# A change to a kernel

A Trainium2 kernel in Tile. Each change is traced through the code before it is run; then its result is given, and at the end why.

## The inputs

From the reference program:

~~~python
D_MODEL = 1024
BATCH = 1
SEQ = 512
DEPTH = 1
ROPE_THETA = 500000.0
POS_OFFSET_MAX = 4096
MLA_HEADS = 8
MLA_NOPE = 64
MLA_ROPE = 32
MLA_V = 64
Q_LORA = 256
KV_LORA = 128
ATTN_QBLOCK = 128
MOBA_HEADS = 8
MOBA_HD = 64
MOBA_ROT = MOBA_HD // 4
MOBA_BLOCK = 256
MOBA_TOPK = 3
MOBA_QCHUNK = 128
MIX_WIDTH = MLA_HEADS * MLA_V + MOBA_HEADS * MOBA_HD
IN_COLS = Q_LORA + KV_LORA + MLA_ROPE + 3 * MOBA_HEADS * MOBA_HD
N_EXPERTS = 32
MOE_TOPK = 4
D_FF = 1024
SWIGLU_LIMIT = 7.0
SWIGLU_ALPHA = 1.702
MOE_BLOCK = 128
DN_ALPHA = (2.0 * DEPTH) ** 0.25
DN_BETA = (8.0 * DEPTH) ** -0.25
kernel_name = 'hymba_mla_moba_gptoss_deepnorm'
~~~

The reference program's inputs, by name, type and shape:

~~~text
x: float32 [1, 512, 1024]
positions: int32 [1, 512]
w_in: float32 [1, 1024, 1952]
q_a_norm: float32 [1, 256]
w_q_b: float32 [1, 256, 768]
kv_a_norm: float32 [1, 128]
w_kv_b: float32 [1, 128, 1024]
w_o: float32 [1, 1024, 1024]
ln1_g: float32 [1, 1024]
ln1_b: float32 [1, 1024]
w_router: float32 [1, 1024, 32]
b_router: float32 [1, 32]
w_gate: float32 [1, 32, 1024, 1024]
b_gate: float32 [1, 32, 1024]
w_up: float32 [1, 32, 1024, 1024]
b_up: float32 [1, 32, 1024]
w_down: float32 [1, 32, 1024, 1024]
b_down: float32 [1, 32, 1024]
ln2_g: float32 [1, 1024]
ln2_b: float32 [1, 1024]
~~~

## The kernel

This version passes the check below. Parts that the changes do not touch are left out, as marked.

~~~python
import math
from contextlib import ExitStack
import numpy as np
import concourse.bass as bass
import concourse.tile as tile
from concourse import mybir
from concourse._compat import with_exitstack
F32 = mybir.dt.float32
F32R = mybir.dt.float32r
BF16 = mybir.dt.bfloat16
I32 = mybir.dt.int32
AF = mybir.ActivationFunctionType
ALU = mybir.AluOpType
AX = mybir.AxisListType
PSUM = bass.MemoryType.PSUM
DRAM = bass.MemoryType.DRAM
P = 128
T = 512
NT = T // P
D = 1024
KD = D // P
E = 32
FF = 1024
DN_ALPHA = 2.0 ** 0.25
NLARGE = 16
NFIX = 1
NEG = -1.0e30
NBMAX = 64
RANK_OF_STEP = [0, 1]
# ... lines 30 to 32 left out
LARGE = [r < NLARGE for r in RANK_OF_STEP]
_C = {}
def _const_array():
    cols = []
    def put(name, a):
        a = np.asarray(a, np.float32)
        off = sum(c.shape[1] for c in cols)
        _C[name] = (off, a.shape[1])
        cols.append(a)
    p = np.arange(P)
    put("ident", np.eye(P))
    put("iota", np.tile(np.arange(T)[None, :], (P, 1)))
    ia = (500000.0 ** (-np.arange(0, 32, 2) / 32.0)).astype(np.float32)
    ib = (500000.0 ** (-np.arange(0, 16, 2) / 16.0)).astype(np.float32)
    put("invrow", np.tile(np.concatenate([ia, ib])[None, :], (P, 1)))
# ... lines 48 to 55 left out
    put("keyrow", np.tile(key[None, :], (P, 1)))
# ... lines 57 to 64 left out
    put("seqrow", np.tile(seq[None, :], (P, 1)))
    put("iodup", np.tile(np.concatenate([np.arange(64)] * 2 + [np.arange(64, 96)] * 4)[None, :], (P, 1)))
    put("j64", np.tile((64.0 * np.arange(8))[None, :], (P, 1)))
    return np.ascontiguousarray(np.concatenate(cols, 1))
CONST = _const_array()
def _const_bf16():
    import ml_dtypes
    p = np.arange(P)
    a = np.concatenate([np.eye(P), np.where(p[None, :] <= p[:, None], 0.0, NEG), p[:, None] < p[None, :],
                        np.ones((P, P))], 1)
    return np.ascontiguousarray(a.astype(ml_dtypes.bfloat16))
CONSTB = _const_bf16()
@with_exitstack
def kernel_body(ctx: ExitStack, tc: tile.TileContext, a: dict, out: bass.AP, dbg=None):
    nc = tc.nc
    dbg = dbg or {}
    V, S, G, PE = nc.vector, nc.scalar, nc.gpsimd, nc.tensor
    cp = ctx.enter_context(tc.tile_pool(name="cp", bufs=1))
    ring = ctx.enter_context(tc.tile_pool(name="ring", bufs=8))
    dr = ctx.enter_context(tc.tile_pool(name="dr", bufs=1, space=DRAM))
    def rtile(name, dt=F32):
        return ring.tile([P, 4096], dt, tag="ring", name=name)
    NW = CONST.shape[1]
    x1d = dr.tile([T, D], F32, name="x1d")
    hxh, hxl = rtile("hxh", F32R), rtile("hxl", F32R)
    hq, hk, hwk, hwv, hat, hpt = (rtile(n) for n in ("hq", "hk", "hwk", "hwv", "hat", "hpt"))
    def k8(ap):
        return ap.rearrange("p (k t) -> p k t", k=KD)
# ... lines 93 to 101 left out
    cst = cp.tile([P, NW], F32, name="cst")
    def C(name):
        o, n = _C[name]
        return cst[:, o:o + n]
    post = cp.tile([P, NT], I32, name="post")
    gT = cp.tile([P, 3], F32, name="gT")
    cstb = cp.tile([P, 4, P], BF16, name="cstb")
    identb, cmaskb, ustrb, onesb = (cstb[:, i, :] for i in range(4))
    epst = cp.tile([P, 3], F32, name="epst")
    dumm = epst[:, 2:3]
    tokc = cp.tile([P, NT, 2], BF16, name="tokc")
# ... lines 113 to 127 left out
    ident = C("ident")
    V.memset(epst[:, 0:1], 1e-6)
    V.memset(epst[:, 1:2], 1e-5)
    pp = ctx.enter_context(tc.tile_pool(name="pp", bufs=8, space=PSUM))
    def bank(name):
        return pp.tile([P, 512], F32, tag="b", name=name)
    pE = tc.alloc_tile_pool(name="pE", bufs=1, side="right")
    qkT = pE.tile([P, 8, T], F32, name="qkT")
    vmo = pE.tile([P, NT, 512], F32, name="vmo")
    pB = tc.alloc_tile_pool(name="pB", bufs=1)
    def wsplit(src, n, name):
        h = pB.tile([P, 512], F32R, tag="wh", name="h" + name, bufs=3)
        l = pB.tile([P, 512], F32R, tag="wl", name="l" + name, bufs=3)
        S.copy(h[:, 0:n], src)
        V.tensor_tensor(l[:, 0:n], src, h[:, 0:n].bitcast(F32), ALU.subtract)
        return h, l
    def proj_k(ps, k, h, l, n, ts_=range(NT)):
        for t in ts_:
            o = ps[t][:, 0:n]
            tt = slice(t * P, (t + 1) * P)
            PE.matmul(o, xh[:, k, tt], h[:, 0:n], start=(k == 0), stop=False)
            PE.matmul(o, xh[:, k, tt], l[:, 0:n], start=False, stop=False)
            PE.matmul(o, xl[:, k, tt], h[:, 0:n], start=False, stop=(k == KD - 1))
    INV2PI = 1.0 / (2.0 * math.pi)
    MAGIC = 12582912.0
# ... lines 153 to 155 left out
        for dst, sh, off in ((sn, 0.0, 0.0), (cn, 0.25, math.pi / 2)):
# ... lines 157 to 167 left out
    cs = pB.tile([P, 2, NT, 24], F32, name="cs")
    posf = pB.tile([P, NT], F32, name="posf")
    ang = pB.tile([P, NT, 24], F32, name="ang")
    nb0 = pB.tile([P, NT, 24], F32, name="nb0")
    sins = []
    def trig():
        V.tensor_copy(posf, post)
        V.tensor_tensor(ang, posf.unsqueeze(2).to_broadcast([P, NT, 24]),
                        C("invrow").unsqueeze(1).to_broadcast([P, NT, 24]), ALU.mult)
        yield from sincos(ang, nb0, cs[:, 1], cs[:, 0])
        V.tensor_scalar(angT, posb_i, C("invT"), None, ALU.mult)
        yield from sincos(angT, nbT, sinT, cosT)
    angT = hk[:, 512:1024]
    nbT = hk[:, 1024:1536]
    sinT = pB.tile([P, T], F32, name="sinT")
    cosT = pB.tile([P, T], F32, name="cosT")
# ... lines 184 to 194 left out
    class Proj:
        def __init__(self):
            self.pend = []
            self.spl = {}
            self.left = 3 * KD * 2
            self.steps = self.gen()
        def adv(self, n=1):
            for _ in range(n):
                next(self.steps, None)
        def split(self, g):
            if g >= 3 * KD or g in self.spl:
                return
            if g == 2 * KD:
                assert prep_done[0]
                nc.sync.dma_start(wV, a["wB"][2])
            w = (wQ, wK, wV)[g // KD]
            self.spl[g] = wsplit(w[:, g % KD, :], 512, f"s{g}")
# ... lines 212 to 234 left out
        def evac(self, ci, t, ps):
# ... lines 236 to 238 left out
            tok = pB.tile([P, 512], F32, tag="tok", name=f"tok{ci}_{t}", bufs=4)
            S.activation(tok, ps, AF.Copy, scale=0.125 if ci == 0 else 1.0)
            tv = tok.rearrange("p (h d) -> p h d", h=8)
            u = pB.tile([P, 8, 2, 8], F32, tag="ropu", name=f"ru{ci}_{t}")
            w_ = pB.tile([P, 8, 2, 8], F32, tag="ropw", name=f"rw{ci}_{t}")
# ... lines 244 to 251 left out
            def tr():
                pt = bank(f"ptok{ci}_{t}")
                for j in range(4):
                    PE.transpose(pt[:, j * P:(j + 1) * P], tok[:, j * P:(j + 1) * P], ident)
                V.tensor_copy(qkT[:, ci * 4:ci * 4 + 4, t * P:(t + 1) * P],
                              pt.rearrange("p (j q) -> p j q", j=4))
            self.pend.append(tr)
    pj = Proj()
    lat = pB.tile([P, NT, 416], F32, name="lat")
    latT = pB.tile([P, 3, T], F32, name="latT")
    junk = pB.tile([P, 256], BF16, name="junk")
    ss = pB.tile([P, 2, NT], F32, name="ss")
    kro = pB.tile([P, NT, 4, 32], F32, name="kro")
    krt = pB.tile([P, 4, NT, 16], F32, name="krt")
    SC_A = 1.0 / math.sqrt(96.0)
# ... lines 267 to 270 left out
    for dst in sins:
# ... lines 272 to 334 left out
    class Unit:
        count = 0
        def __init__(self, pr, i, pool):
            self.pr, self.i, self.pool = pr, i, pool
            self.n = (i + 1) * P
            self.un = Unit.count
            Unit.count += 1
            self.tg = f"{pr}_{i}"
        def scores(self):
# ... lines 344 to 357 left out
            nmrs = pool.tile([P, 4], F32, tag="nm", name="nm" + tg, bufs=3)
            self.nm, self.rs = nmrs[:, 0:2], nmrs[:, 2:4]
            self.pb = pb0 if self.un % 2 else pool.tile([P, 2, T], F32, tag="pb", name="pb" + tg)
# ... lines 361 to 365 left out
        def norm(self):
            n = self.n
            V.reciprocal(self.rs, self.rs)
            for s in range(2):
                V.tensor_scalar(self.pb[:, s, :n], self.pb[:, s, :n], self.rs[:, s:s + 1], None, ALU.mult)
        def trans(self):
            n, i = self.n, self.i
            self.PT = PTb[self.un % 2]
            for s in range(2):
                pt = bank(f"pt{self.tg}_{s}")
                for j in range(i + 1):
                    PE.transpose(pt[:, j * P:(j + 1) * P], self.pb[:, s, j * P:(j + 1) * P], ident)
                if s == 0:
                    V.tensor_copy(self.PT[:, s, 0:n], pt[:, 0:n])
                else:
                    S.copy(self.PT[:, s, 0:n], pt[:, 0:n])
        def av(self):
            pr, i = self.pr, self.i
            pv = bank("av" + self.tg)
            v, hh = (vml, pr) if pr < 4 else (vmo, pr - 4)
            for j in range(i + 1):
                for s in range(2):
                    c0 = (2 * hh + s) * 64
                    PE.matmul(pv[64 * s:64 * s + 64, 0:P], v[:, j, c0:c0 + 64],
                              self.PT[:, s, j * P:(j + 1) * P], start=(j == 0), stop=(j == i))
            S.copy(attnT[:, pr, i * P:(i + 1) * P], pv[:, 0:P])
            if pr >= 4:
                moba_av[i] += 1
    pipe = [None, None]
    def run_units(units, fill, flush=False):
        for u in units + ([None, None] if flush else []):
            p1, p2_ = pipe
# ... lines 398 to 421 left out
        last = t == NT - 1
# ... lines 423 to 433 left out
    def mix_to(n):
        while mix_pos[0] < n and mix_step():
            pass
    def bfill(u, w):
        if u.pr >= 4 or u.i == 3:
            pj.adv(100)
            while pj.pend:
                pj.pend.pop(0)()
            if u.pr >= 4 and w:
                mix_to(min(3, u.pr - 3))
        else:
            pj.adv(1)
    run_units([Unit(pr, i, pB) for pr, i in seqB], bfill)
    pB.release()
    accp = ctx.enter_context(tc.tile_pool(name="accp", bufs=1))
    acc = accp.tile([P, NT, D], F32, name="acc")
    RT = accp.tile([P, NT, 5, E], BF16, name="RT")
    PG = accp.tile([P, NT, 2 * E], F32, name="PG")
    TTr = accp.tile([P, T], F32R, name="TT")
    TT = TTr.bitcast(F32)
    psel = accp.tile([96, E], BF16, name="psel")
    ordi = accp.tile([1, E], I32, name="ordi")
    nbi = accp.tile([1, 1], I32, name="nbi")
    cnt = accp.tile([P, E + 1], F32, name="cnt")
    rank = accp.tile([P, 1], F32, name="rank")
    capc = accp.tile([P, 1], F32, name="capc")
    nbc = accp.tile([P, 1], F32, name="nbc")
    b3 = accp.tile([96, 2, FF], BF16, name="b3")
    br = accp.tile([P, E], F32, name="br")
    maskd = accp.tile([P, NT, 4, E], BF16, name="maskd")
    pg = accp.tile([P, NT, 4, E], F32, name="pg")
    p2 = tc.alloc_tile_pool(name="p2", bufs=1)
    lng = p2.tile([P, 2, D], F32, name="lng")
    wr = p2.tile([P, KD, E], F32, name="wr")
# ... lines 468 to 471 left out
    def load_acc(t):
        nc.sync.dma_start(acc[:, t, :], a["x"][t * P:(t + 1) * P, :])
# ... lines 474 to 479 left out
    def wload(src, e, name, nchunk=1):
        sv = src[e].rearrange("o (p k) f -> p (o k f)", p=P)
        ts = []
        for h in range(2):
            w = rtile(f"{name}{h}")
            n = 4096 // nchunk
            for c in range(nchunk):
                nc.sync.dma_start(w[:, n * c:n * c + n], sv[:, 4096 * h + n * c:4096 * h + n * c + n])
            ts.append(w.rearrange("p (k f) -> p k f", k=4))
        return ts
    e0 = bass.ds(0, 1)
    early = [wload(a["w_gate"], e0, "wg0"), wload(a["w_up"], e0, "wu0")]
    def bias_prep(i):
        bs = bst[i]
        S.copy(b3[:, i], bs)
        V.tensor_tensor(bs[32:64], bs[32:64], b3[32:64, i], ALU.subtract)
        V.tensor_tensor(bs[64:96], bs[64:96], b3[64:96, i], ALU.subtract)
        yield
        S.copy(b3[32:64, i], bs[32:64])
        S.copy(b3[64:96, i], bs[64:96])
        yield
        V.tensor_tensor(bs[64:96], bs[64:96], b3[64:96, i], ALU.subtract)
        S.copy(b3[64:96, i], bs[64:96])
        yield
    def layer_norm(z, dst, gb, t, pool):
        st = pool.tile([P, 2, 6], F32, tag="lnst", name=f"lnst{t}", bufs=2)
        mv = pool.tile([P, 2], F32, tag="lnmv", name=f"lnmv{t}", bufs=2)
        nb = pool.tile([P, 1], F32, tag="lnnb", name=f"lnnb{t}", bufs=2)
# ... lines 508 to 521 left out
    iota = C("iota")
    def gen_ln(t):
        while t not in mix_done:
            yield
        z = acc[:, t, :]
        x1 = p2.tile([P, D], F32, tag="x1", name=f"x1_{t}")
# ... lines 528 to 531 left out
        x1T = p2.tile([P, KD, P], F32, tag="x1T", name=f"x1T{t}")
# ... lines 533 to 545 left out
        ls = p2.tile([P, P], F32, tag="ls", name=f"ls{t}")
        V.tensor_copy(ls, pl[:, 0:P])
        S.activation(z, x1, AF.Copy, scale=DN_ALPHA)
# ... lines 549 to 551 left out
        lg = p2.tile([P, E], F32, tag="lg", name=f"lg{t}")
# ... lines 553 to 556 left out
        mx = p2.tile([P, 8], F32, tag="mx8", name=f"mx8{t}")
        mi = p2.tile([P, 8], mybir.dt.uint32, tag="mi8", name=f"mi8{t}")
        tv = p2.tile([P, 4], F32, tag="tv", name=f"tv{t}")
        tsn = p2.tile([P, 2], F32, tag="ts", name=f"ts{t}")
        ts, nv0 = tsn[:, 0:1], tsn[:, 1:2]
        mif = p2.tile([P, 4], F32, tag="mif", name=f"mif{t}")
        eq = p2.tile([P, 4, E], F32, tag="eq", name=f"eq{t}")
# ... lines 564 to 586 left out
    def chain(*gs):
        for g in gs:
            yield from g
    lnq = chain(gen_ln(0), gen_ln(1), gen_ln(2), gen_ln(3))
    bq = chain(bias_prep(0), bias_prep(1))
    def cfill(u, w):
# ... lines 593 to 607 left out
        if u.i == 3 and q >= 4:
            next(lnq, None)
    run_units([Unit(pr, i, p2) for i in range(1, NT) for pr in range(4, 8)], cfill, True)
    S.activation(dumm, epst[:, 0:1], AF.Sqrt)
    if "attnT" in dbg:
        nc.sync.dma_start(dbg["attnT"], attnT)
    mix_to(KD * NT)
    early.append(wload(a["w_down"], e0, "wd0"))
    tk = C("tokid")
    G.tensor_copy(tokc[:, :, 0], tk[:, 0:NT])
    G.tensor_copy(tokc[:, :, 1], tk[:, NT:])
    G.tensor_copy(RT[:, :, 0, :], tk[:, 0:NT].unsqueeze(2).to_broadcast([P, NT, E]))
    G.tensor_copy(RT[:, :, 1, :], tk[:, NT:].unsqueeze(2).to_broadcast([P, NT, E]))
    for _ in lnq:
        pass
    p2.release()
    pE.release()
    p3 = ctx.enter_context(tc.tile_pool(name="p3", bufs=1))
    def ps_gu(name):
        return bank(name)
    def ps_tr(name):
        return bank(name).rearrange("p (a b) -> p a b", a=4)
    def ps_cb(name):
        return [bank(f"{name}c{c}") for c in range(2)]
    bd3 = p3.tile([96, D], F32R, name="bd3")
    Y = [p3.tile([P, 2, 512], F32R, name=f"Y{i}") for i in range(2)]
    Z = [p3.tile([P, 4, 256], F32R, name=f"Z{i}") for i in range(2)]
    ip = p3.tile([P, 2], F32, name="ip")
    iz = p3.tile([P, 4], F32, name="iz")
    Yo = [z_.rearrange("p a b -> p (a b)").rearrange("p (a b) -> p a b", a=2) for z_ in Z]
    ipo = iz[:, 0:2]
    def bdown_load():
        bds = []
        for h, tag in enumerate(("g512", "sg")):
            b = p3.tile([P, 512], F32, tag=tag, name=f"bds{h}")[0:96]
            for r in range(3):
                nc.sync.dma_start(b[32 * r:32 * r + 32], a["b_down"][:, 512 * h:512 * h + 512])
            bds.append(b)
        return bds
    def bdown_prep(bds):
        for h in range(2):
            hs = slice(512 * h, 512 * h + 512)
            S.copy(bd3[:, hs], bds[h])
            V.tensor_tensor(bd3[32:64, hs], bds[h][32:64], bd3[32:64, hs].bitcast(F32), ALU.subtract)
    def route_oh(n, posc, large):
        No = 256 if large else 128
        oh = p3.tile([P, NT, 256], BF16, tag="oh", name=f"oh{n}")
        V.tensor_tensor(oh[:, :, 0:No], C("iodup")[:, 0:No].unsqueeze(1).to_broadcast([P, NT, No]),
                        posc.to_broadcast([P, NT, No]), ALU.is_equal)
        return oh
    def route_tiles(n):
        xs = p3.tile([P, 2, 8], F32, tag="xs", name=f"xs{n}", bufs=3)
        ix = p3.tile([P, 2], F32, tag="ix", name=f"ix{n}", bufs=4)
        gt = p3.tile([P, 2], F32, tag="gt", name=f"gt{n}", bufs=4)
        ii = p3.tile([96, 1], I32, tag="ii", name=f"ii{n}", bufs=3)
        return xs, ix, gt, ii
    def route_mm(px, oh, rhs_t, large, n):
        for c in range(2 if large else 1):
            for t in range(NT):
                PE.matmul(px[:, 8 * c:8 * c + n], oh[:, t, 128 * c:128 * c + 128], rhs_t(t),
                          start=(t == 0), stop=(t == NT - 1))
    def gather(n, ii, ix, large):
        Cn = 96 if large else 64
        V.tensor_copy(ii[0:64], ix[0:64, 0:1])
        if large:
            V.tensor_copy(ii[64:96], ix[64:96, 1:2])
        xg = p3.tile([96, D], F32, tag="xg", name=f"xg{n}")
        G.indirect_dma_start(out=xg[0:Cn], out_offset=None, in_=x1d,
                             in_offset=bass.IndirectOffsetOnAxis(ap=ii[0:Cn], axis=0))
        return xg
    def route(n, oh, rhs_t, large):
        px = ps_tr(f"px{n}").rearrange("p a b -> p (a b)")
        route_mm(px, oh, rhs_t, large, 5)
        nx = 2 if large else 1
        xs, ix, gt, ii = route_tiles(n)
        V.tensor_copy(xs[:, 0:nx, 0:5], px[:, 0:16].rearrange("p (a b) -> p a b", a=2)[:, 0:nx, 0:5])
        V.tensor_tensor(ix[:, 0:nx], xs[:, 0:nx, 0], xs[:, 0:nx, 1], ALU.add)
        V.tensor_reduce(gt[:, 0:nx], xs[:, 0:nx, 2:5], AX.X, ALU.add)
        return gather(n, ii, ix, large), ix, gt
    def load_x(n, xg, large):
        Cn = 96 if large else 64
        xgT = p3.tile([P, KD, 96], F32, tag="xgT", name=f"xgT{n}", bufs=2)
        xv = xg.rearrange("n (p k) -> n k p", k=KD)
        for h in range(2):
            pt = ps_tr(f"pxg{n}{h}")
            for j in range(4):
                PE.transpose(pt[:, j, 0:Cn], xv[0:Cn, 4 * h + j, :], ident[0:Cn, 0:Cn])
            S.copy(xgT[:, 4 * h:4 * h + 4, 0:Cn], pt[:, :, 0:Cn])
        return xgT
    def mat64(ps, xt, w, sel, brow, rot=0, ks=range(KD)):
        for k in ks:
            for c in range(2):
                hf = c ^ rot
                PE.matmul(ps[64 * c:64 * c + 64, :], xt[:, k, 0:64], w[k // 4][:, k % 4, hf * 512:(hf + 1) * 512],
                          start=(k == 0), stop=(k == KD - 1 and brow is None))
        if brow is not None and ks[-1] == KD - 1:
            for c in range(2):
                PE.matmul(ps[64 * c:64 * c + 64, :], sel.to_broadcast([96, 64]), brow[:, c * 512:(c + 1) * 512],
                          start=False, stop=True)
    def mat32(o, xt, w, sel, brow, ks=range(KD)):
        for k in ks:
            for c in range(4):
                PE.matmul(o[32 * c:32 * c + 32, :], xt[:, k, 64:96], w[k // 4][:, k % 4, c * 256:(c + 1) * 256],
                          start=(k == 0), stop=False)
        if ks[-1] == KD - 1:
            for c in range(4):
                PE.matmul(o[32 * c:32 * c + 32, :], sel.to_broadcast([96, 32]), brow[:, c * 256:(c + 1) * 256],
                          start=False, stop=True)
    def matd32(ps, ht, wd, lam):
        for k in range(KD):
            for c in range(4):
                q = (c - lam) % 4
                PE.matmul(ps[32 * c:32 * c + 32, 0:256], ht[:, k, :], wd[k // 4][:, k % 4, q * 256:(q + 1) * 256],
                          start=(k == 0), stop=(k == KD - 1))
    def swi_g1(n, pgt, N):
        g = p3.tile([P, N], F32, tag=f"g{N}", name=f"g{n}")
        sg = p3.tile([P, 512], F32, tag="sg", name=f"sg{n}")[:, 0:N]
        V.tensor_scalar(g, pgt, 7.0, None, ALU.min)
        S.activation(sg, g, AF.Sigmoid, scale=1.702)
        return g, sg
    def swi_g2(g, sg):
        V.tensor_tensor(g, g, sg, ALU.mult)
    def swi_u(n, g, pup, N):
        u = p3.tile([P, 512], F32, tag="sg", name=f"u{n}") if N == 512 else \
            p3.tile([P, N], F32, tag=f"u{N}", name=f"u{n}")
        V.tensor_scalar(u, pup, 7.0, -7.0, ALU.min, ALU.max)
        V.scalar_tensor_tensor(u, u, 1.0, g, ALU.add, ALU.mult)
        return u
    class Combine:
        def __init__(self, pair, grp, t, first):
            self.pair, self.grp, self.t, self.first = pair, grp, t, first
        def prep(self):
            ts_ = slice(self.t * P, (self.t + 1) * P)
            self.ohp = p3.tile([P, 2, P], F32R, tag="ohp", name=f"ohp{self.pair}_{self.t}")
            for c in range(2):
                V.tensor_scalar(self.ohp[:, c, :], iota[:, ts_], ip[:, c:c + 1], None, ALU.is_equal)
            if self.grp is not None:
                self.ohz = p3.tile([P, 4, P], F32R, tag="ohz", name=f"ohz{self.pair}_{self.t}")
                for q in range(4):
                    V.tensor_scalar(self.ohz[:, q, :], iota[:, ts_], iz[:, q:q + 1], None, ALU.is_equal)
        def mm(self):
            ts_ = slice(self.t * P, (self.t + 1) * P)
            self.cb = cb = ps_cb(f"cb{self.pair}_{self.t}")
            if self.first:
                for c in range(2):
                    PE.matmul(cb[c], TTr[0:96, ts_], bd3[:, c * 512:(c + 1) * 512], start=True, stop=False)
            for c in range(2):
                for pi in range(2):
                    PE.matmul(cb[c], self.ohp[:, c, :], Y[pi][:, c, :],
                              start=(not self.first and pi == 0), stop=(self.grp is None and pi == 1))
            if self.grp is not None:
                for q in range(4):
                    for pi in range(2):
                        PE.matmul(cb[q // 2][:, (q % 2) * 256:(q % 2 + 1) * 256], self.ohz[:, q, :],
                                  Z[pi][:, q, :], start=False, stop=(pi == 1 and q % 2 == 1))
        def add(self):
            for c in range(2):
                av = acc[:, self.t, c * 512:(c + 1) * 512]
                V.tensor_tensor(av, av, self.cb[c], ALU.add)
    def combine_single(n, t):
        cb = ps_cb(f"cs{n}_{t}")
        ts_ = slice(t * P, (t + 1) * P)
        ohp = p3.tile([P, 2, P], F32R, tag="ohp", name=f"ohs{n}_{t}", bufs=1)
        for c in range(2):
            V.tensor_scalar(ohp[:, c, :], iota[:, ts_], ipo[:, c:c + 1], None, ALU.is_equal)
        for c in range(2):
            r = slice(64 * c, 64 * c + 64)
            for pi in range(2):
                PE.matmul(cb[c], ohp[r, c, :], Yo[pi][r, c, :], start=(pi == 0), stop=(pi == 1))
        for c in range(2):
            av = acc[:, t, c * 512:(c + 1) * 512]
            V.tensor_tensor(av, av, cb[c], ALU.add)
    def emit_y(pd, ix, gt, par, Yt, ipt):
        for c in range(2):
            r = slice(64 * c, 64 * c + 64)
            hf = c ^ par
            S.activation(Yt[0][r, hf, :], pd[r], AF.Copy, scale=gt[r, 0:1])
            V.scalar_tensor_tensor(Yt[1][r, hf, :], pd[r], gt[r, 0:1], Yt[0][r, hf, :].bitcast(F32),
                                   ALU.mult, ALU.subtract)
            V.tensor_copy(ipt[r, hf:hf + 1], ix[r, 0:1])
    def transpose_h(n, h):
        hT = p3.tile([P, KD, 64], F32, tag="hT", name=f"hT{n}")
        pt = ps_tr(f"pht{n}")
        for j in range(4):
            PE.transpose(pt[:, j, :], h[:, j * P:(j + 1) * P], ident)
        S.copy(hT.rearrange("p (c j) n -> p c j n", c=2), pt.rearrange("p j (c n) -> p c j n", c=2))
        return hT
    nop2 = lambda: None
    def step_small(n, par, xt, sel, wg, wu, wd, ix, gt, cbs, pre=nop2, mid=nop2):
        if cbs:
            cbs[0].prep()
        pre()
        pg_ = ps_gu(f"pg{n}")
        mat64(pg_, xt, wg, sel, b3[:, 0, :])
        g, sg = swi_g1(n, pg_, 512)
        mid()
        if cbs:
            cbs[0].mm()
            cbs[1].prep()
            cbs[0].add()
            cbs[1].mm()
        swi_g2(g, sg)
        if cbs:
            cbs[2].prep()
            cbs[1].add()
        pu_ = ps_gu(f"pu{n}")
        mat64(pu_, xt, wu, sel, b3[:, 1, :])
        h = swi_u(n, g, pu_, 512)
        if cbs:
            cbs[2].mm()
            cbs[3].prep()
        hT = transpose_h(n, h)
        if cbs:
            cbs[2].add()
            cbs[3].mm()
            cbs[3].add()
        pd = ps_gu(f"pd{n}")
        mat64(pd, hT, wd, None, None, par)
        emit_y(pd, ix, gt, par, Y, ip)
    def step_large(n, par, lam, xt, sel, wg, wu, wd, ix, gt, pre, mid, mid2):
        pre()
        pg_ = ps_gu(f"pg{n}")
        pgz = ps_gu(f"pgz{n}")
        mat64(pg_, xt, wg, sel, b3[:, 0, :], ks=range(0, 4))
        mat32(pgz[:, 0:256], xt, wg, sel, b3[:, 0, :], range(0, 4))
        mat64(pg_, xt, wg, sel, b3[:, 0, :], ks=range(4, KD))
        g, sg = swi_g1(n, pg_, 512)
        mat32(pgz[:, 0:256], xt, wg, sel, b3[:, 0, :], range(4, KD))
        swi_g2(g, sg)
        mid()
        gz, sgz = swi_g1(f"z{n}", pgz[:, 0:256], 256)
        pu_ = ps_gu(f"pu{n}")
        mat64(pu_, xt, wu, sel, b3[:, 1, :])
        swi_g2(gz, sgz)
        h = swi_u(n, g, pu_, 512)
        puz = ps_gu(f"puz{n}")
        mat32(puz[:, 0:256], xt, wu, sel, b3[:, 1, :], range(0, 4))
        hT = transpose_h(n, h)
        mat32(puz[:, 0:256], xt, wu, sel, b3[:, 1, :], range(4, KD))
        mid2()
        h32 = swi_u(f"z{n}", gz, puz[:, 0:256], 256)
        pd = ps_gu(f"pd{n}")
        mat64(pd, hT, wd, None, None, par, range(0, 5))
        hT3 = p3.tile([P, KD, 32], F32, tag="hT3", name=f"hT3{n}")
        pt = ps_tr(f"pht3{n}")
        for j in range(2):
            PE.transpose(pt[:, j, :], h32[:, j * P:(j + 1) * P], ident)
        S.copy(hT3.rearrange("p (q j) n -> p q j n", j=2),
               pt[:, 0:2, :].rearrange("p j (q n) -> p q j n", n=32))
        mat64(pd, hT, wd, None, None, par, range(5, KD))
        emit_y(pd, ix, gt, par, Y, ip)
        pd2 = ps_gu(f"pd2{n}")
        matd32(pd2, hT3, wd, lam)
        for c in range(4):
            r = slice(32 * c, 32 * c + 32)
            q = (c - lam) % 4
            S.activation(Z[0][r, q, :], pd2[r, 0:256], AF.Copy, scale=gt[r, 1:2])
            V.scalar_tensor_tensor(Z[1][r, q, :], pd2[r, 0:256], gt[r, 1:2], Z[0][r, q, :].bitcast(F32),
                                   ALU.mult, ALU.subtract)
            V.tensor_copy(iz[r, q:q + 1], ix[r, 1:2])
    def ov_mat(ps, xt, src, es, sel, brow):
        sv = src[es].rearrange("o (p k) f -> p (o k f)", p=P)
        w = [outb.rearrange("p (k f) -> p k f", k=4)] * 2
        for h in range(2):
            nc.sync.dma_start(outb, sv[:, 4096 * h:4096 * h + 4096])
            mat64(ps, xt, w, sel, brow, ks=range(4 * h, 4 * h + 4))
    def overflow(nv):
        tbd = dr.tile([NBMAX, P, 10], F32, name="tbd")
        ob = tailbuf[:, 2048:4096]
        tb = ob[:, 0:NBMAX * 10].rearrange("p (b f) -> p b f", f=10)
        ind = ob[:, 1024:1024 + NBMAX]
        t2 = ob[:, 1152:1152 + NBMAX]
        cum = ob[:, 1280:1281]
        cue = ob[:, 1281:1282]
        nb_ = ob[0:32, 1284:1285]
        us = ob[0:32, 1408:1536].rearrange("p (a e) -> p a e", a=4)
        on = ob[0:32, 1700:1700 + P]
        bi = iota[:, 0:NBMAX]
        V.memset(on, 1.0)
        V.memset(tb, 0.0)
        V.tensor_copy(us, ustrb[0:32, 0:32].unsqueeze(1).to_broadcast([32, 4, 32]))
        px = ps_tr("ovc").rearrange("p a b -> p (a b)")
        PE.matmul(px[:, 0:1], us.rearrange("p a e -> p (a e)"), nbc[0:32], start=True, stop=True)
        V.tensor_copy(cum, px[:, 0:1])
        V.tensor_tensor(cue, cum, nbc, ALU.add)
# ... lines 893 to 895 left out
        V.tensor_copy(tb[0:96, :, 8], ind[0:96])
        V.tensor_scalar(t2, bi, cum, 64.0, ALU.subtract, ALU.mult)
        V.tensor_scalar(t2, t2, capc, None, ALU.add)
        V.tensor_tensor(t2, t2, ind, ALU.mult)
        ps = ps_tr("ovs").rearrange("p a b -> p (a b)")
        PE.matmul(ps[:, 0:NBMAX], on, t2[0:32], start=True, stop=True)
        st_ = ob[:, 1600:1600 + NBMAX]
        V.tensor_copy(st_, ps[:, 0:NBMAX])
        V.tensor_scalar(t2, ind, C("eid"), None, ALU.mult)
        pe_ = ps_tr("ove").rearrange("p a b -> p (a b)")
        PE.matmul(pe_[:, 0:NBMAX], on, t2[0:32], start=True, stop=True)
        V.tensor_copy(tb[:, :, 9], pe_[:, 0:NBMAX])
        for t in range(NT):
            pa = ps_gu(f"ova{t}")
            PE.matmul(pa[:, 0:NBMAX], TT[96:128, t * P:(t + 1) * P], ind[96:128], start=True, stop=True)
            V.tensor_tensor(tb[:, :, t], pa[:, 0:NBMAX], st_, ALU.subtract)
            for r in (0, 64):
                pb_ = ps_gu(f"ovb{t}{r}")
                PE.matmul(pb_[:, 0:NBMAX], TT[r:r + 32, t * P:(t + 1) * P], ind[r:r + 32], start=True, stop=True)
                if r == 0:
                    V.tensor_copy(tb[:, :, 4 + t], pb_[:, 0:NBMAX])
                else:
                    V.tensor_tensor(tb[:, :, 4 + t], tb[:, :, 4 + t], pb_[:, 0:NBMAX], ALU.add)
        nc.sync.dma_start(tbd.rearrange("b p f -> p b f"), tb)
        with tc.For_i(0, nv, 1) as i:
            row = p3.tile([P, 10], F32, name="ovrow")
            nc.sync.dma_start(row, tbd[bass.ds(i, 1)].rearrange("o p f -> p (o f)"))
            ei = p3.tile([1, 1], I32, name="ovei")
            V.tensor_copy(ei, row[0:1, 9:10])
            e = nc.sync.value_load(ei, min_val=0, max_val=E - 1)
            es = bass.ds(e, 1)
            sel = p3.tile([96, 1], BF16, name="ovsel")
            V.tensor_copy(sel, row[0:96, 8:9])
            rt = p3.tile([P, NT, 5], BF16, name="ovrt")
            gr_ = p3.tile([P, NT], F32, name="ovgr")
            V.tensor_copy(rt[:, :, 0], RT[:, :, 0, 0])
            V.tensor_copy(rt[:, :, 1], RT[:, :, 1, 0])
            V.tensor_copy(rt[:, :, 2], row[:, 4:8])
            V.tensor_tensor(gr_, row[:, 4:8], rt[:, :, 2], ALU.subtract)
            V.tensor_copy(rt[:, :, 3], gr_)
            V.tensor_tensor(gr_, gr_, rt[:, :, 3], ALU.subtract)
            V.tensor_copy(rt[:, :, 4], gr_)
            xg, ix, gt = route(100, route_oh(100, row[:, 0:NT].unsqueeze(2), False), lambda t: rt[:, t, :], False)
            xt = load_x(100, xg, False)
            pg_ = ps_gu("ovpg")
            ov_mat(pg_, xt, a["w_gate"], es, sel, b3[:, 0, :])
            g, sg = swi_g1(100, pg_, 512)
            swi_g2(g, sg)
            pu_ = ps_gu("ovpu")
            ov_mat(pu_, xt, a["w_up"], es, sel, b3[:, 1, :])
            hT = transpose_h(100, swi_u(100, g, pu_, 512))
            pd = ps_gu("ovpd")
            ov_mat(pd, hT, a["w_down"], es, None, None)
            emit_y(pd, ix, gt, 0, Yo, ipo)
            for t in range(NT):
                combine_single(100, t)
    def lstep(s):
        e = nc.sync.value_load(ordi[0:1, s:s + 1], min_val=0, max_val=E - 1)
        es = bass.ds(e, 1)
        return (wload(a["w_gate"], es, f"wg{s}"), wload(a["w_up"], es, f"wu{s}"),
                wload(a["w_down"], es, f"wd{s}", 2 if s == E - 1 else 1))
    def roh(s):
        return route_oh(s, PG[:, :, s:s + 1], LARGE[s])
    def rstep(s, oh):
        return route(s, oh, lambda t: RT[:, t, :, s], LARGE[s])
    lam_of, nl = {}, 0
    for s in range(E):
# ... lines 963 to 965 left out
    px0 = bank("px0")
    route_mm(px0, oh0, lambda t: tokc[:, t, :], True, 2)
    xs0, ix0, gt0, ii0 = route_tiles(0)
    V.tensor_reduce(ix0, px0[:, 0:16].rearrange("p (a b) -> p a b", a=2)[:, :, 0:2], AX.X, ALU.add)
    xg0 = gather(0, ii0, ix0, True)
    bds = bdown_load()
    scr = p3.tile([P, 256], F32, tag="u256", name="scr")
    scr_off = [0]
    def sct(n, rows=P):
        o = scr_off[0]
        scr_off[0] += n
        return scr[0:rows, o:o + n]
# ... lines 978 to 984 left out
    for t in range(NT):
        PE.transpose(ptt[:, t * P:(t + 1) * P], pg[:, t].rearrange("p a e -> p (a e)"), ident)
    V.tensor_copy(cnt, pc[:, 0:E + 1])
    krow = sct(E)
# ... lines 989 to 996 left out
    pcol = sct(E, E)
    V.tensor_scalar(pcol, C("seqrow")[0:E], rank[0:E], None, ALU.is_equal)
    po = bank("po")
    PE.matmul(po[0:1, 0:E], C("eid")[0:E, :], pcol, start=True, stop=True)
    V.tensor_scalar(psel, C("seqrow")[0:96], rank[0:96], None, ALU.is_equal)
    V.tensor_scalar(pbk, C("seqblk"), rank, None, ALU.is_equal)
    V.tensor_copy(ordi, po[0:1, 0:E])
    V.tensor_tensor(TTr[64:96], ptt[64:96], TT[64:96], ALU.subtract)
    xts = {0: load_x(0, xg0, True)}
    ppg = bank("ppg").rearrange("p (t c) -> p t c", t=NT)[:, :, 0:2 * E]
    for t in range(NT):
        PE.matmul(ppg[:, t, :], TT[:, t * P:(t + 1) * P], pbk, start=True, stop=True)
    V.tensor_copy(PG, ppg)
    gs = PG[:, :, E:2 * E]
    gr = p3.tile([P, NT, E], F32, tag="g256", name="gr")
    V.tensor_copy(RT[:, :, 2, :], gs)
    V.tensor_tensor(gr, gs, RT[:, :, 2, :], ALU.subtract)
    V.tensor_copy(RT[:, :, 3, :], gr)
    V.tensor_tensor(gr, gr, RT[:, :, 3, :], ALU.subtract)
    V.tensor_copy(RT[:, :, 4, :], gr)
    bdown_prep(bds)
    oh1 = roh(1)
    def late_prep():
        pxg = bank("pxg0")
        route_mm(pxg, oh0, lambda t: RT[:, t, 2:5, 0], True, 3)
        V.tensor_reduce(gt0, pxg[:, 0:16].rearrange("p (a b) -> p a b", a=2)[:, :, 0:3], AX.X, ALU.add)
        V.tensor_scalar(capc, rank, float(NLARGE), 32.0, ALU.is_lt, ALU.mult)
        V.tensor_scalar(capc, capc, 64.0, None, ALU.add)
        ov = sct(1)
        V.tensor_tensor(ov, cnt[:, E:E + 1], capc, ALU.subtract)
        nbj = sct(8)
        V.tensor_scalar(nbj, C("j64"), ov, None, ALU.is_lt)
        V.tensor_reduce(nbc, nbj, AX.X, ALU.add)
        nbb = sct(1, E).bitcast(BF16)[:, 0:1]
        V.tensor_copy(nbb, nbc[0:E])
        pn = bank("pn")
        PE.matmul(pn[0:1, 0:1], nbb, onesb[0:E, 0:1], start=True, stop=True)
        V.tensor_copy(nbi, pn[0:1, 0:1])
    routed = {0: (xg0, ix0, gt0)}
    weights = {0: early}
    queue = []
    grp_ready = []
    ohs = {}
    def tail_setup():
        nc.sync.dma_start(gb2[:, 0, :], a["ln2_g"].partition_broadcast(P))
        nc.sync.dma_start(gb2[:, 1, :], a["ln2_b"].partition_broadcast(P))
    for s in range(E):
        if s + 1 < E:
            weights[s + 1] = lstep(s + 1)
        if s == E - 1:
            tailbuf, outb = rtile("tailbuf"), rtile("outb")
            gb2 = tailbuf[:, 0:2048].rearrange("p (a d) -> p a d", a=2)
            tail_setup()
            nv = nc.values_load(nbi[0:1, 0:1], min_val=0, max_val=NBMAX)
            with tc.If(nv > 0):
                overflow(nv)
        wg, wu, wd = weights.pop(s)
        xg, ix, gt = routed.pop(s)
        def ld(s=s):
            if s + 1 < E:
                xts[s + 1] = load_x(s + 1, routed[s + 1][0], LARGE[s + 1])
            if s + 2 < E:
                routed[s + 2] = rstep(s + 2, ohs.pop(s + 2))
        def oh_(s=s):
            if s + 2 < E:
                ohs[s + 2] = roh(s + 2)
        lam = lam_of.get(s)
        args = (xts.pop(s), psel[:, s:s + 1], wg, wu, wd, ix, gt)
        if s == 0:
            def mid0():
                routed[1] = rstep(1, oh1)
                oh_()
                late_prep()
            step_large(s, 0, 0, *args, nop2, mid0, ld)
        elif lam is None:
            step_small(s, s % 2, *args, queue, oh_, ld)
            queue = []
        else:
            assert not queue
            step_large(s, s % 2, lam % 4, *args, oh_, ld, nop2)
        if lam is not None and (lam % 4 == 3 or lam == NLARGE - 1):
            grp_ready.append(lam // 4)
        if s % 2 == 1:
            g_ = grp_ready.pop(0) if grp_ready else None
            queue = [Combine(s // 2, g_, t, s == 1) for t in range(NT)]
        if "step" in dbg and s + 1 == dbg["step"]:
            break
    assert all(q_.grp is None for q_ in queue)
    pz = {}
    def acc_to_psum(t):
        pz[t] = ps_cb(f"cbz{t}")
        for c in range(2):
            PE.matmul(pz[t][c], ident, acc[:, t, c * 512:(c + 1) * 512], start=True, stop=False)
    def finish(t):
        q_ = queue[t]
        for c in range(2):
            for pi in range(2):
                PE.matmul(pz[t][c], q_.ohp[:, c, :], Y[pi][:, c, :], start=False, stop=(pi == 1))
    def ln2(t):
        z = pz[t]
        st = p3.tile([P, 2, 6], F32, tag="lnst", name=f"lnst2{t}", bufs=2)
        mv = p3.tile([P, 2], F32, tag="lnmv", name=f"lnmv2{t}", bufs=2)
        nb = p3.tile([P, 2], F32, tag="lnnb", name=f"lnnb2{t}", bufs=2)
        o = outb[:, t * D:(t + 1) * D]
        for h in range(2):
            V.bn_stats(st[:, h, :], z[h])
        V.bn_aggr(mv, st)
        S.activation(nb[:, 0:1], mv[:, 1:2], AF.Sqrt, scale=1.0, bias=epst[:, 1:2])
        V.reciprocal(nb[:, 0:1], nb[:, 0:1])
        V.tensor_scalar(nb[:, 1:2], mv[:, 0:1], nb[:, 0:1], -1.0, ALU.mult, ALU.mult)
        return z, nb, o
    def ln2_apply(t, z, nb, o):
        for h in range(2):
            hs = slice(512 * h, 512 * h + 512)
            S.activation(o[:, hs], z[h], AF.Identity, scale=nb[:, 0:1], bias=nb[:, 1:2])
            G.tensor_tensor(o[:, hs], o[:, hs], gb2[:, 0, hs], ALU.mult)
            V.tensor_tensor(o[:, hs], o[:, hs], gb2[:, 1, hs], ALU.add)
            nc.sync.dma_start(out[t * P:(t + 1) * P, hs], o[:, hs])
    if "step" in dbg:
        return
    S.activation(dumm, epst[:, 0:1], AF.Sqrt)
    queue[0].prep()
    acc_to_psum(0)
    acc_to_psum(1)
    prev = None
    for t in range(NT):
        finish(t)
        if t + 2 < NT:
            acc_to_psum(t + 2)
        if t + 1 < NT:
            queue[t + 1].prep()
        cur = (t,) + ln2(t)
        if prev is not None:
            ln2_apply(*prev)
        prev = cur
    ln2_apply(*prev)
def host_arrays(x, positions, w_in, q_a_norm, w_q_b, kv_a_norm, w_kv_b, w_o, ln1_g, ln1_b,
                w_router, b_router, w_gate, b_gate, w_up, b_up, w_down, b_down, ln2_g, ln2_b):
    f = np.ascontiguousarray
    x2 = np.asarray(x)[0]
    wi = np.asarray(w_in)[0].reshape(KD, P, 1952).transpose(1, 0, 2)
    wq = np.asarray(w_q_b)[0].reshape(2, P, 8, 96).transpose(1, 0, 2, 3)
    rope = wq[..., 64:]
    wqb = np.concatenate([wq[..., :64], rope, rope[..., 16:], rope[..., :16]], -1).reshape(P, 2, 1024)
    wkv = np.asarray(w_kv_b)[0].reshape(P, 8, 128)
    wkvb = np.concatenate([wkv[..., :64].reshape(P, 512), wkv[..., 64:].reshape(P, 512)], -1)
    pos = np.asarray(positions)[0]
    return {
        "x": f(x2),
        "xT": f(x2.T.reshape(KD, P, T).transpose(1, 0, 2)),
        "positions": f(pos[None, :]),
        "pos_tok": f(pos.reshape(NT, P).T),
        "consts": CONST,
        "constb": CONSTB.reshape(P, 4, P),
        "wA": f(wi[:, :, 0:416]),
        "wB": f(np.stack([wi[:, :, 416 + 512 * i:416 + 512 * (i + 1)] for i in range(3)])),
        "gT": f(np.concatenate([np.asarray(q_a_norm)[0].reshape(2, P).T, np.asarray(kv_a_norm)[0].reshape(1, P).T], 1)),
        "wqb": f(wqb),
        "wkvb": f(wkvb),
        "w_o": f(np.asarray(w_o)[0].reshape(KD, P, D).transpose(1, 0, 2).reshape(P, KD * D)),
        "ln1_g": f(np.asarray(ln1_g)), "ln1_b": f(np.asarray(ln1_b)),
        "ln2_g": f(np.asarray(ln2_g)), "ln2_b": f(np.asarray(ln2_b)),
        "w_router": f(np.asarray(w_router)[0].reshape(KD, P, E).transpose(1, 0, 2)),
        "b_router": f(np.asarray(b_router)),
        "w_gate": f(np.asarray(w_gate)[0]), "b_gate": f(np.asarray(b_gate)[0]),
        "w_up": f(np.asarray(w_up)[0]), "b_up": f(np.asarray(b_up)[0]),
        "w_down": f(np.asarray(w_down)[0].reshape(E, KD, P, D).transpose(0, 2, 1, 3).reshape(E, FF, D)),
        "b_down": f(np.asarray(b_down)[0]),
    }
def kernel(**inputs):
# ... lines 1167 to 1169 left out
    arrs = host_arrays(**{k: np.asarray(v) for k, v in inputs.items()})
    nc = _bacc.Bacc("TRN2", target_bir_lowering=False, num_devices=1)
    aps = {k: nc.dram_tensor(k, v.shape, mybir.dt.from_np(v.dtype), kind="ExternalInput").ap()
           for k, v in arrs.items()}
    o = nc.dram_tensor("out_0_dram", (T, D), F32, kind="ExternalOutput").ap()
# ... lines 1175 to 1179 left out
~~~

## The check

Each version is built for the chip and then run in the instruction-level simulator with its race detector on. The run must end, and the outputs must be finite and agree with the reference within bounds. A version can fail by a data race, a semaphore race, a deadlock, NaN or inf, wrong values, a read of memory that it has not written, or a refusal by the build. The simulator fills memory that was never written with NaN and refuses most reads of bytes that still belong to an earlier tile. Tile gives a tile its slot at its first write; tiles of one tag take their slots in the order in which the code first writes them, while other ready work may be reordered; a deadlock over slots is found when the kernel is built.

## Change 1, to the kernel above

~~~diff
--- before.py
+++ after.py
@@ -666,16 +666,17 @@
             for t in range(NT):
                 PE.matmul(px[:, 8 * c:8 * c + n], oh[:, t, 128 * c:128 * c + 128], rhs_t(t),
                           start=(t == 0), stop=(t == NT - 1))
-    def gather(n, ii, ix, large):
+    def gather(n, ii, ix, large, xg=None):
         Cn = 96 if large else 64
         V.tensor_copy(ii[0:64], ix[0:64, 0:1])
         if large:
             V.tensor_copy(ii[64:96], ix[64:96, 1:2])
-        xg = p3.tile([96, D], F32, tag="xg", name=f"xg{n}")
+        if xg is None:
+            xg = p3.tile([P, D], F32, tag="xg", name=f"xg{n}")
         G.indirect_dma_start(out=xg[0:Cn], out_offset=None, in_=x1d,
                              in_offset=bass.IndirectOffsetOnAxis(ap=ii[0:Cn], axis=0))
         return xg
-    def route(n, oh, rhs_t, large):
+    def route(n, oh, rhs_t, large, dst=None):
         px = ps_tr(f"px{n}").rearrange("p a b -> p (a b)")
         route_mm(px, oh, rhs_t, large, 5)
         nx = 2 if large else 1
@@ -683,7 +684,7 @@
         V.tensor_copy(xs[:, 0:nx, 0:5], px[:, 0:16].rearrange("p (a b) -> p a b", a=2)[:, 0:nx, 0:5])
         V.tensor_tensor(ix[:, 0:nx], xs[:, 0:nx, 0], xs[:, 0:nx, 1], ALU.add)
         V.tensor_reduce(gt[:, 0:nx], xs[:, 0:nx, 2:5], AX.X, ALU.add)
-        return gather(n, ii, ix, large), ix, gt
+        return gather(n, ii, ix, large, dst), ix, gt
     def load_x(n, xg, large):
         Cn = 96 if large else 64
         xgT = p3.tile([P, KD, 96], F32, tag="xgT", name=f"xgT{n}", bufs=2)
@@ -793,19 +794,19 @@
         S.copy(hT.rearrange("p (c j) n -> p c j n", c=2), pt.rearrange("p j (c n) -> p c j n", c=2))
         return hT
     nop2 = lambda: None
-    def step_small(n, par, xt, sel, wg, wu, wd, ix, gt, cbs, pre=nop2, mid=nop2):
+    def step_small(n, par, xt, sel, wg, wu, wd, ix, gt, cbs, pre=nop2, mid=nop2, last=False):
         if cbs:
             cbs[0].prep()
         pre()
         pg_ = ps_gu(f"pg{n}")
         mat64(pg_, xt, wg, sel, b3[:, 0, :])
         g, sg = swi_g1(n, pg_, 512)
-        mid()
         if cbs:
             cbs[0].mm()
             cbs[1].prep()
             cbs[0].add()
             cbs[1].mm()
+        mid()
         swi_g2(g, sg)
         if cbs:
             cbs[2].prep()
@@ -823,7 +824,14 @@
             cbs[3].add()
         pd = ps_gu(f"pd{n}")
         mat64(pd, hT, wd, None, None, par)
-        emit_y(pd, ix, gt, par, Y, ip)
+        if last:
+            Yl = p3.tile([P, 2, 512], F32, tag="xg", name="Yl")
+            emit_last(pd, ix, gt, par, Yl)
+            for c in range(2):
+                V.tensor_copy(ip[64 * c:64 * c + 64, c:c + 1], ix[64 * c:64 * c + 64, 0:1])
+            return Yl
+        else:
+            emit_y(pd, ix, gt, par, Y, ip)
     def step_large(n, par, lam, xt, sel, wg, wu, wd, ix, gt, pre, mid, mid2):
         pre()
         pg_ = ps_gu(f"pg{n}")
@@ -935,7 +943,8 @@
             V.tensor_copy(rt[:, :, 3], gr_)
             V.tensor_tensor(gr_, gr_, rt[:, :, 3], ALU.subtract)
             V.tensor_copy(rt[:, :, 4], gr_)
-            xg, ix, gt = route(100, route_oh(100, row[:, 0:NT].unsqueeze(2), False), lambda t: rt[:, t, :], False)
+            xg, ix, gt = route(100, route_oh(100, row[:, 0:NT].unsqueeze(2), False), lambda t: rt[:, t, :], False,
+                               ob[:, 0:D])
             xt = load_x(100, xg, False)
             pg_ = ps_gu("ovpg")
             ov_mat(pg_, xt, a["w_gate"], es, sel, b3[:, 0, :])
@@ -1032,6 +1041,103 @@
         pn = bank("pn")
         PE.matmul(pn[0:1, 0:1], nbb, onesb[0:E, 0:1], start=True, stop=True)
         V.tensor_copy(nbi, pn[0:1, 0:1])
+    def emit_last(pd, ix, gt, par, Yl):
+        for c in range(2):
+            r = slice(64 * c, 64 * c + 64)
+            hf = c ^ par
+            if c and par:
+                V.tensor_scalar(Yl[r, hf, :], pd[r], gt[r, 0:1], None, ALU.mult)
+            else:
+                S.activation(Yl[r, hf, :], pd[r], AF.Copy, scale=gt[r, 0:1])
+    def step_last(Yl, xt, sel, wg, wu, wd, ix, gt):
+        n = E - 1
+        ohl = [p3.tile([P, 2, P], F32, tag="ohp", name="ohl0")]
+        ohl += [ohl_[:, 2 * i:2 * i + 2, :] for ohl_ in
+                (p3.tile([P, 4, P], F32, tag="ohz", name="ohl1"),) for i in range(2)]
+        ohl.append(p3.tile([P, 2, P], F32, tag="u256", name="ohl3"))
+        for c in range(2):
+            r = slice(64 * c, 64 * c + 64)
+            V.tensor_copy(ip[r, 1 - c:2 - c], ix[r, 0:1])
+        pg_ = ps_gu(f"pg{n}")
+        mat64(pg_, xt, wg, sel, b3[:, 0, :])
+        g, sg = swi_g1(n, pg_, 512)
+        S.activation(dumm, epst[:, 0:1], AF.Sqrt)
+        for t in range(NT):
+            for c in range(2):
+                V.tensor_scalar(ohl[t][:, c, :], iota[:, t * P:(t + 1) * P], ip[:, c:c + 1], None, ALU.is_equal)
+        swi_g2(g, sg)
+        pu_ = ps_gu(f"pu{n}")
+        mat64(pu_, xt, wu, sel, b3[:, 1, :])
+        h = swi_u(n, g, pu_, 512)
+        pz = {}
+        def acc_to_psum(t):
+            pz[t] = ps_cb(f"cbz{t}")
+            for c in range(2):
+                PE.matmul(pz[t][c], ident, acc[:, t, c * 512:(c + 1) * 512], start=True, stop=False)
+        def finish(t):
+            for c in range(2):
+                PE.matmul(pz[t][c], ohl[t][:, c, :], Yl[:, c, :], start=False, stop=True)
+        acc_to_psum(0)
+        hT = transpose_h(n, h)
+        acc_to_psum(1)
+        acc_to_psum(2)
+        pd = ps_gu(f"pd{n}")
+        mat64(pd, hT, wd, None, None, 1)
+        emit_last(pd, ix, gt, 1, Yl)
+        mvs, post_ = {}, []
+        def stats(t):
+            st = p3.tile([P, 2, 6], F32, tag="lnst", name=f"lnst2{t}", bufs=2)
+            mv = p3.tile([P, 2], F32, tag="lnmv", name=f"lnmv2{t}", bufs=2)
+            nb = p3.tile([P, 2], F32, tag="lnnb", name=f"lnnb2{t}", bufs=2)
+            for hh in range(2):
+                V.bn_stats(st[:, hh, :], pz[t][hh])
+            V.bn_aggr(mv, st)
+            S.activation(nb[:, 0:1], mv[:, 1:2], AF.Sqrt, scale=1.0, bias=epst[:, 1:2])
+            mvs[t] = mv, nb
+        def apply(t):
+            mv, nb = mvs[t]
+            z = pz[t]
+            V.reciprocal(nb[:, 0:1], nb[:, 0:1])
+            if modes[t] != "AA":
+                V.scalar_tensor_tensor(nb[:, 1:2], mv[:, 0:1], -1.0, nb[:, 0:1], ALU.mult, ALU.mult)
+            for hh in range(2):
+                hs = slice(512 * hh, 512 * hh + 512)
+                o = outb[:, t * D + 512 * hh:t * D + 512 * hh + 512]
+                gg, bb = gb2[:, 0, hs], gb2[:, 1, hs]
+                ov = out[t * P:(t + 1) * P, hs]
+                if modes[t][hh] == "A":
+                    V.scalar_tensor_tensor(o, z[hh], mv[:, 0:1], gg, ALU.subtract, ALU.mult)
+                    V.scalar_tensor_tensor(o, o, nb[:, 0:1], bb, ALU.mult, ALU.add)
+                    nc.sync.dma_start(ov, o)
+                    continue
+                S.activation(o, z[hh], AF.Identity, scale=nb[:, 0:1], bias=nb[:, 1:2])
+                G.tensor_tensor(o, o, gg, ALU.mult)
+                if modes[t][hh] == "C":
+                    G.tensor_tensor(o, o, bb, ALU.add)
+                    nc.sync.dma_start(ov, o)
+                else:
+                    def add(o=o, bb=bb, ov=ov):
+                        V.tensor_tensor(o, o, bb, ALU.add)
+                        nc.sync.dma_start(ov, o)
+                    post_.append(add)
+        modes = ("CB", "CB", "AB", "AA")
+        finish(0)
+        finish(1)
+        acc_to_psum(3)
+        finish(2)
+        finish(3)
+        stats(0)
+        stats(1)
+        apply(0)
+        stats(2)
+        apply(1)
+        while post_:
+            post_.pop(0)()
+        stats(3)
+        apply(2)
+        while post_:
+            post_.pop(0)()
+        apply(3)
     routed = {0: (xg0, ix0, gt0)}
     weights = {0: early}
     queue = []
@@ -1068,8 +1174,10 @@
                 oh_()
                 late_prep()
             step_large(s, 0, 0, *args, nop2, mid0, ld)
+        elif s == E - 1:
+            step_last(Yl, *args)
         elif lam is None:
-            step_small(s, s % 2, *args, queue, oh_, ld)
+            Yl = step_small(s, s % 2, *args, queue, oh_, ld, s == E - 2)
             queue = []
         else:
             assert not queue
@@ -1081,55 +1189,8 @@
             queue = [Combine(s // 2, g_, t, s == 1) for t in range(NT)]
         if "step" in dbg and s + 1 == dbg["step"]:
             break
-    assert all(q_.grp is None for q_ in queue)
-    pz = {}
-    def acc_to_psum(t):
-        pz[t] = ps_cb(f"cbz{t}")
-        for c in range(2):
-            PE.matmul(pz[t][c], ident, acc[:, t, c * 512:(c + 1) * 512], start=True, stop=False)
-    def finish(t):
-        q_ = queue[t]
-        for c in range(2):
-            for pi in range(2):
-                PE.matmul(pz[t][c], q_.ohp[:, c, :], Y[pi][:, c, :], start=False, stop=(pi == 1))
-    def ln2(t):
-        z = pz[t]
-        st = p3.tile([P, 2, 6], F32, tag="lnst", name=f"lnst2{t}", bufs=2)
-        mv = p3.tile([P, 2], F32, tag="lnmv", name=f"lnmv2{t}", bufs=2)
-        nb = p3.tile([P, 2], F32, tag="lnnb", name=f"lnnb2{t}", bufs=2)
-        o = outb[:, t * D:(t + 1) * D]
-        for h in range(2):
-            V.bn_stats(st[:, h, :], z[h])
-        V.bn_aggr(mv, st)
-        S.activation(nb[:, 0:1], mv[:, 1:2], AF.Sqrt, scale=1.0, bias=epst[:, 1:2])
-        V.reciprocal(nb[:, 0:1], nb[:, 0:1])
-        V.tensor_scalar(nb[:, 1:2], mv[:, 0:1], nb[:, 0:1], -1.0, ALU.mult, ALU.mult)
-        return z, nb, o
-    def ln2_apply(t, z, nb, o):
-        for h in range(2):
-            hs = slice(512 * h, 512 * h + 512)
-            S.activation(o[:, hs], z[h], AF.Identity, scale=nb[:, 0:1], bias=nb[:, 1:2])
-            G.tensor_tensor(o[:, hs], o[:, hs], gb2[:, 0, hs], ALU.mult)
-            V.tensor_tensor(o[:, hs], o[:, hs], gb2[:, 1, hs], ALU.add)
-            nc.sync.dma_start(out[t * P:(t + 1) * P, hs], o[:, hs])
     if "step" in dbg:
         return
-    S.activation(dumm, epst[:, 0:1], AF.Sqrt)
-    queue[0].prep()
-    acc_to_psum(0)
-    acc_to_psum(1)
-    prev = None
-    for t in range(NT):
-        finish(t)
-        if t + 2 < NT:
-            acc_to_psum(t + 2)
-        if t + 1 < NT:
-            queue[t + 1].prep()
-        cur = (t,) + ln2(t)
-        if prev is not None:
-            ln2_apply(*prev)
-        prev = cur
-    ln2_apply(*prev)
 def host_arrays(x, positions, w_in, q_a_norm, w_q_b, kv_a_norm, w_kv_b, w_o, ln1_g, ln1_b,
                 w_router, b_router, w_gate, b_gate, w_up, b_up, w_down, b_down, ln2_g, ln2_b):
     f = np.ascontiguousarray
~~~

### Trace

1. The hunks, in order.
 - `gather`/`route`: optional destination; the tag "xg" tile grows from [96, D] to [P, D].
 - `step_small`: `mid()` moves behind `cbs[1].mm()`; new flag `last`, which puts `Yl` under tag "xg" and writes `ip` itself.
 - `overflow`: the gather lands in `ob[:, 0:D]`.
 - New `emit_last` and `step_last`: tags "ohp", "ohz", "u256", "lnst", "lnmv", "lnnb", PSUM tag "b".
 - Main loop: s=31 goes to `step_last`, s=30 passes `last=True`.
 - The old tail (`queue[t]`, `finish`, `ln2`, `ln2_apply`) is removed.

2. Names and arguments. `args` is (xt, sel, wg, wu, wd, ix, gt), which matches `step_last(Yl, xt, sel, wg, wu, wd, ix, gt)`. For s=30 the call gives n, par, seven args, cbs=queue, pre=`oh_`, mid=`ld`, last=True. `emit_last` is a local defined before the loop. `gb2` and `outb` are assigned at the top of s=31. `Yl` is None for earlier small steps and is the tile after s=30; s=31 does not run `step_small`, so it is not overwritten.

3. Is step 30 small, and step 31 not large? `assert not queue` in the large branch forbids a large step after an odd one, so s=30 is small. The old `assert all(q_.grp is None ...)` held in the passing version, so s=31 completed no large group. RANK_OF_STEP is partly left out, but sixteen large steps limited to 0 and the odd steps fit 0, 1, 3, ..., 29. So `step_last` with 64 rows only suits s=31, and the last Z group is consumed by the queue in step 30.

4. Slot of "xg" (one buffer). At s=29 `ld` runs `load_x(30)` and then `rstep(31)`, whose gather fills xg31. At s=30 `ld` runs `load_x(31)`, the last reader of xg31; `s + 2 < E` is false, so no further gather. `Yl` is first written in `emit_last` after `mat64(pd, ...)`, later in code. The release of xg31 waits only for earlier PE transposes, so no cycle. Both shapes are 4096 bytes per partition.

5. Would overflow at s=31 ask for "xg" while `Yl` lives? It passes `ob[:, 0:D]`, so `if xg is None` is false and no tile is requested. `ob[:, 0:1024]` covers `tb` (640 columns) but not `ind` at 1024. `tb` was last read by the `tbd` DMA before the loop, and rows are reread from `tbd`; Tile orders the overwrite after that read. `load_x` reads rows 0..63, exactly those the gather wrote. Part of `overflow` is left out; the printed loop body has no other use of `ob`.

6. The moved `mid`, s=2 as a first trip: PSUM first writes run pg(1), cb0(2), cb1(2), pxg0, pxg1, px: eight. Next comes pu, which needs pg's slot, whose only reader is the `min` in `swi_g1`, already earlier. cb0's readers (`cbs[0].add`) precede `mid`; cb1's `add` precedes pu. A middle trip, s=16, is the same. At s=30 px is absent. Every reused bank has its readers earlier in the code, so no wait points forward. "ohp" has one slot: prep(1) follows mm(0), prep(2) follows mm(1). `oh` is written in `pre` and read by `rstep` inside the later `mid`, still the same step.

7. Indices for the pair 30/31. In step 30, par=0: rows 64c hold half c, `Yl[r, c]` and `ip[64c.., c]`. In step 31, `mat64(..., 1)` puts half c^1 in rows 64c; `emit_last` with par=1 writes `Yl[r, c^1]`, and `ip[r, 1-c]` agrees. Columns 0 and 1 of `Yl` and `ip` are thus complete on all 128 rows. Does overwriting `ip` in step 30 hit a pending Combine? All four preps of cbs come before `pd`; none left. Step 31 writes the other cells before `ohl` reads any of them.

8. Operands. `ohl` and `Yl` are both F32, so the matmul runs unsplit on fp32; dropping the F32R high and low halves loses nothing. `emit_last` reads one PSUM input plus a pointer scalar. In `emit_last` for par=1, ScalarE reads pd rows 0-63 and VectorE rows 64-127: the Trainium skill's PSUM page says different quadrants of one bank do not collide, and Tile adds its own order.

9. Reused slots in step_last. "ohp" holds 1024 bytes, "ohz" 2048, "u256" 1024; the same sizes as before. The last "ohp" user is cbs[3] of step 30 or `combine_single`; "ohz" that of the step 30 queue; "u256" the last large step. All readers are earlier. ohl[1] and ohl[2] are halves of the four-wide tile.

10. Banks in step 31: pg, pu, cbz0 (2), pht, cbz1 (2), cbz2 (2), pd. At pd, live are six cbz, pht and pd: eight at most, with pg and pu read out by `swi_g1` and `swi_u`. cbz3 needs two: pht is freed by the `S.copy` of `transpose_h`, pd by `emit_last`. Both precede `acc_to_psum(3)`. finish(0) and finish(1) need only `Yl`. No bank waits on a layer-norm read that comes later. Does `acc` miss anything at `acc_to_psum(0)`? The step 30 adds and the overflow adds are before it. Each cbz bank holds one group: `start=True` from ident, then one `stop=True`, since `Yl` is a single term per c. Good.

11. Layer norm slots, two each: stats(0), stats(1), apply(0), then stats(2) takes mv0/nb0, whose last readers are in apply(0). The deferred `add` keeps only o, bb, ov. stats(3) follows apply(1). Then apply(2) and apply(3) use mv2 and mv3. No tile is needed after its slot is given away.

12. Arithmetic. Mode A: (z - mean)*g, then *rstd + b, equal to the reference form. One PSUM input, gg in SBUF, legal. Modes B and C: nb1 = mean * -1 * rstd; ScalarE applies it; then g and b. `modes[2]="AB"` is not "AA", so nb1 is written before its B half reads it; t=3 "AA" never reads nb1. GpSimd touches only `outb` and `gb2`, SBUF. Post entries: t=0 and t=1 flush after apply(1), t=2 after apply(2). Outputs issued: eight halves, all stored.

13. Does removing the old tail lose a write? The Sqrt preload reappears after the sigmoid; a set switch is inserted by the compiler per the Trainium skill's ScalarE page. The queue built after s=31 is unused, and its contribution is what `finish` adds.

14. Forecast: no fault found. The riskiest new access is `Yl` in the single "xg" slot across the overflow block, closed by the `ob[:, 0:D]` destination and by `load_x(31)` preceding `emit_last`. The version is expected to pass.

Verdict before the run: it passes the check (chance of passing: 88 in 100).

### Result

The version passed the check.

## Why change 1 passed

A near version deadlocked:

~~~text
DeadlockException: Deadlock detected!
Tile xg100_9689 (needed by I-9578, BassTileConditionalBlock from kernel.py::1155) is waiting for a slot of tag 'xg' of pool 'p3' (bufs=1); all of that tag's slots are held by Yl_9555.
If the tiles on a line above must be live at the same time, raise bufs= for their tag or give some of them another tag.
  line 1234, in kernel: with _tile.TileContext(nc) as tc:
~~~

From that version to this one:

~~~diff
--- before.py
+++ after.py
@@ -667,14 +667,15 @@
                 PE.matmul(px[:, 8 * c:8 * c + n], oh[:, t, 128 * c:128 * c + 128], rhs_t(t),
                           start=(t == 0), stop=(t == NT - 1))
-    def gather(n, ii, ix, large):
+    def gather(n, ii, ix, large, xg=None):
         Cn = 96 if large else 64
         V.tensor_copy(ii[0:64], ix[0:64, 0:1])
         if large:
             V.tensor_copy(ii[64:96], ix[64:96, 1:2])
-        xg = p3.tile([96, D], F32, tag="xg", name=f"xg{n}")
+        if xg is None:
+            xg = p3.tile([P, D], F32, tag="xg", name=f"xg{n}")
         G.indirect_dma_start(out=xg[0:Cn], out_offset=None, in_=x1d,
                              in_offset=bass.IndirectOffsetOnAxis(ap=ii[0:Cn], axis=0))
         return xg
-    def route(n, oh, rhs_t, large):
+    def route(n, oh, rhs_t, large, dst=None):
         px = ps_tr(f"px{n}").rearrange("p a b -> p (a b)")
         route_mm(px, oh, rhs_t, large, 5)
@@ -684,5 +685,5 @@
         V.tensor_tensor(ix[:, 0:nx], xs[:, 0:nx, 0], xs[:, 0:nx, 1], ALU.add)
         V.tensor_reduce(gt[:, 0:nx], xs[:, 0:nx, 2:5], AX.X, ALU.add)
-        return gather(n, ii, ix, large), ix, gt
+        return gather(n, ii, ix, large, dst), ix, gt
     def load_x(n, xg, large):
         Cn = 96 if large else 64
@@ -943,5 +944,6 @@
             V.tensor_tensor(gr_, gr_, rt[:, :, 3], ALU.subtract)
             V.tensor_copy(rt[:, :, 4], gr_)
-            xg, ix, gt = route(100, route_oh(100, row[:, 0:NT].unsqueeze(2), False), lambda t: rt[:, t, :], False)
+            xg, ix, gt = route(100, route_oh(100, row[:, 0:NT].unsqueeze(2), False), lambda t: rt[:, t, :], False,
+                               ob[:, 0:D])
             xt = load_x(100, xg, False)
             pg_ = ps_gu("ovpg")
~~~

The easiest place to break was tag "xg" of pool `p3`, which has one buffer. At s=30, `Yl` takes that buffer in `step_small`. Its last readers are the `finish` matmuls in `step_last` at s=31.

Between those two stands `with tc.If(nv > 0): overflow(nv)`, emitted at the top of s=31. It is emitted whatever `nv` turns out to be, so its tiles need slots when the kernel is built.

The near version's `gather` always asked for an "xg" tile, so the overflow block asked for `xg100` while `Yl` held the only slot. The message names exactly that: `xg100_9689`, needed by `BassTileConditionalBlock`, with all slots "held by Yl_9555". `Yl` cannot be released until `finish` has run, and `finish` comes after the block.

In this version the overflow call passes `ob[:, 0:D]`, and `if xg is None` skips the allocation. Those 1024 columns held only `tb`, 640 of them, which the loop reads back row by row from `tbd`; `ind` starts at column 1024.

The rule comes from the message: tiles that must be live together cannot share a tag with one buffer. In the earlier passing kernel the overflow also took "xg", but nothing lived in that slot across the block. No program came out of the deadlocked build.

On a chip. No chip run of this version is shown, and a pass in the simulator leaves that open.

The trace in hindsight. Step 5 decided it: it asked whether overflow would request "xg" while `Yl` lives and closed that with `ob[:, 0:D]`. Step 4 supplied the other half, `load_x(31)` reading xg31 before `emit_last` writes `Yl`.

The recounts agree: eight PSUM tiles up to px in step 6, at most eight banks live at pd in step 10, 640 columns of `tb` against 1024.

Step 3 rested partly on left-out lines, the rest of `RANK_OF_STEP` and `lam_of`; step 5 noted that part of `overflow` is not printed. The result settles that the version builds and that, for the inputs run, its values hold. Whether the overflow body itself executed is not shown.

To carry over. When a new tile borrows a single-buffer tag and stays live across a conditional block, list every tile that the block's body requests under that tag, helper calls included, even if the branch may never be taken at run time.
